# A change to a kernel

A Trainium2 kernel in raw Bass. Each change is traced through the code before it is run; then its result is given, and at the end why.

## The inputs

From the reference program:

~~~python
D_MODEL = 1024
BATCH = 1
SEQ = 512
DEPTH = 1
DEC_BATCH = 8
DEC_SEQ = 1
PAST_LEN = 4096
PAGE_SIZE = 128
D_MIX = D_MODEL
D_REC = D_MIX // 2
D_CONV = D_MIX - D_REC
REC_HEADS = 8
REC_HEAD_DIM = D_REC // REC_HEADS
REC_CONV_W = 4
RG_C = 8.0
CONF_CONV_W = 31
N_MEM = 256
XA_HEADS = 4
XA_HEAD_DIM = D_MODEL // XA_HEADS
N_EXPERTS = 64
TOP_K = 8
N_GROUPS = 8
TOPK_GROUPS = 4
D_EXPERT = D_MODEL // 4
D_SHARED = D_EXPERT
ROUTED_SCALE = 2.5
EXPERT_BLOCK = 128
LN_EPS = 1e-5
ALPHA = (2 * DEPTH) ** 0.25
BETA = (8 * DEPTH) ** -0.25
kernel_name = 'hymba_griffin_conformer_moe_decoder_step'
~~~

The reference program's inputs, by name, type and shape:

~~~text
x_prompt: float32 [1, 512, 1024]
x_sample: float32 [8, 1, 1024]
mem_prompt: float32 [1, 256, 1024]
state_rglru_h: float32 [1, 8, 512]
state_rglru_conv: float32 [1, 8, 3, 512]
state_dwconv: float32 [1, 8, 30, 512]
cache_mem_k: float32 [1, 8, 256, 4, 256]
cache_mem_v: float32 [1, 8, 256, 4, 256]
w_in: float32 [1, 1024, 2048]
b_in: float32 [1, 2048]
w_conv_a: float32 [1, 4, 512]
b_conv_a: float32 [1, 512]
w_rg_a: float32 [1, 8, 64, 64]
b_rg_a: float32 [1, 512]
w_rg_x: float32 [1, 8, 64, 64]
b_rg_x: float32 [1, 512]
rg_lambda: float32 [1, 512]
w_conv_b: float32 [1, 31, 512]
b_conv_b: float32 [1, 512]
ln_c_g: float32 [1, 512]
ln_c_b: float32 [1, 512]
w_out: float32 [1, 1024, 1024]
ln1_g: float32 [1, 1024]
ln1_b: float32 [1, 1024]
w_q: float32 [1, 1024, 1024]
w_k: float32 [1, 1024, 1024]
w_v: float32 [1, 1024, 1024]
w_o: float32 [1, 1024, 1024]
ln2_g: float32 [1, 1024]
ln2_b: float32 [1, 1024]
w_router: float32 [1, 1024, 64]
router_bias: float32 [1, 64]
w1_e: float32 [1, 64, 1024, 256]
w3_e: float32 [1, 64, 1024, 256]
w2_e: float32 [1, 64, 256, 1024]
w1_s: float32 [1, 1024, 256]
w3_s: float32 [1, 1024, 256]
w2_s: float32 [1, 256, 1024]
ln3_g: float32 [1, 1024]
ln3_b: float32 [1, 1024]
~~~

## The kernel

This version passes the check below. Parts that the changes do not touch are left out, as marked.

~~~python
from contextlib import ExitStack
import math
import concourse.bass as bass
from concourse import mybir
ALU = mybir.AluOpType
ACT = mybir.ActivationFunctionType
AX = mybir.AxisListType
F32 = mybir.dt.float32
I32 = mybir.dt.int32
U32 = mybir.dt.uint32
BF16 = mybir.dt.bfloat16
P = 128
D = 1024
KC = D // P
SEQ, NS = 512, 8
T = SEQ + NS
HALF = T // 2
RC = 4
TT = 5
N_MEM, XH, XD = 256, 4, 256
E, FE, TOPK = 64, 256, 8
WA, WB = 4, 31
ALPHA = 2.0 ** 0.25
EPS = 1e-5
RG_C = 8.0
ROUTED_SCALE = 2.5
CAP = 112
NROW = T * TOPK
FAR = 8192.0
ROUNDS = (T + CAP - 1) // CAP
NB = 8
PAR_SPEC = [("b_in", 16), ("w_conv_a", 16), ("b_conv_a", 4), ("b_rg_a", 4), ("b_rg_x", 4), ("rg_lambda", 4),
            ("b_conv_b", 4), ("ln_c_g", 4), ("ln_c_b", 4), ("ln1_g", 8), ("ln1_b", 8), ("ln2_g", 8), ("ln2_b", 8)]
PAR_AT = {}
# ... lines 35 to 38 left out
NPAR = _row
GROUPS = [(f"x{c}", "AV"[c % 2]) for c in range(KC)] + [("par", "V")]
# ... lines 41 to 46 left out
GROUPS += [(f"q{c}", "A") for c in range(KC)] + [("qs", "A")]
ATTENTION = ["sc0", "sc1", "sc2", "pt0", "sc3", "pt1", "pt2", "pt3", "o0", "o1", "o2", "o3", "o4", "o5", "o6", "o7",
             "ssT", "spT"]
GROUPS += [(name, "A") for name in ATTENTION]
GROUPS += [("osa", "A"), ("osb", "V"), ("osT", "A")]
GROUPS += [(f"xo{c}", "V") for c in range(KC)] + [("mean2", "V"), ("var2", "A")]
GROUPS += [("h1a", "A"), ("rt", "A")] + [(f"x2{t}", "A") for t in range(TT)]
GROUPS += [("h3a", "V"), ("h1b", "A"), ("h3b", "V"), ("rank", "V"), ("count", "V")]
GROUPS += [(f"so{t}", "V") for t in range(TT)]
GID = {name: g for g, (name, _) in enumerate(GROUPS)}
LAST_ORDER = [4, 0, 1, 2, 3]
PARTS = [(0, 5), (5, 8)]
POOL_ROWS = (0, 1)
PE_ROWS = [(2, 3, 4), (6, 7)]
DVE_ROWS = [(0,), (5,)]
PAIR = {f"so{t}": t % 3 for t in range(TT)}
A0, A1, A2, A3, A4 = 0, 4160, 8320, 12480, 16640
A_SIZE = A4 + 2080
def at_least(e, n):
    return not isinstance(e, int) or e >= n
def exists(e):
    return not isinstance(e, int) or e < E
def width(t):
    return P if t < TT - 1 else NS
def decoder_step(nc: bass.Bass, ins, outs):
    I = ins
    (o_yp, o_ys, o_hp, o_cap, o_cbp, o_mk, o_mv, o_hs, o_cas, o_cbs) = outs
    with ExitStack() as ctx:
        def sb(name, shape, dt=F32):
            return ctx.enter_context(nc.sbuf_tensor(name, shape, dt))
        def sem(name):
            return ctx.enter_context(nc.semaphore(name))
        x2_rows = nc.dram_tensor("x2_rows", [T, D], F32)
        q_rows = nc.dram_tensor("q_rows", [NS, D], F32)
        y_rows = nc.dram_tensor("y_rows", [NROW, D], F32)
        arena = sb("arena", [P, 3 * 8192])
        act_mem = sb("act_mem", [P, A_SIZE])
# ... lines 84 to 98 left out
        psum = ctx.enter_context(nc.psum_tensor("psum", [P, 4, D], F32))
        def rows(at, k):
            return act_mem[:, at:at + k * T].rearrange("p (k t) -> p k t", k=k)
        def halves(ap):
            return ap.rearrange("p (h t) -> p h t", h=2)
        def col(name, c):
            return par[:, PAR_AT[name] + c:PAR_AT[name] + c + 1]
        xT = rows(A0, KC)
        gT, uT = rows(A1, RC), rows(A1 + RC * T, RC)
        gluT, rT = rows(A2, RC), rows(A2 + RC * T, RC)
        cT, ucT = rows(A3, RC), rows(A3 + RC * T, RC)
# ... lines 110 to 116 left out
        tap_mem = kv_mem[:, 2048:4096].rearrange("p (b n) -> p b n", b=4)
# ... lines 118 to 156 left out
        R = [kv_mem[:, 2048 + 320 * n:2368 + 320 * n].rearrange("p (t e) -> p t e", t=TT) for n in range(6)]
# ... lines 158 to 177 left out
        y_in = [arena[:, 8192 * n:8192 * n + 8192].rearrange("p (j n) -> p j n", j=TOPK) for n in range(3)]
        def wb_tap(c, j):
            return wcb[:, j * RC + c:j * RC + c + 1]
        def wslot(n):
            return arena[:, 8192 * n:8192 * n + 8192].rearrange("p (k n) -> p k n", k=KC)
        def cache(n, b):
            return arena[:, 8192 * n + 2048 * b:8192 * n + 2048 * b + 2048].rearrange("p (m n) -> p m n", m=2)
        def ew(n):
            at = 6144 * n
            return (arena[:, at:at + 4096].rearrange("p (w k n) -> p w k n", w=2, k=KC),
                    arena[:, at + 4096:at + 6144].rearrange("p (k n) -> p k n", k=2))
# ... lines 189 to 211 left out
        s_v = sem("s_v")
        s_glu = sem("s_glu")
        s_uc = sem("s_uc")
        s_convb = sem("s_convb")
        s_convp = sem("s_convp")
        s_memc = sem("s_memc")
        s_tap = sem("s_tap")
# ... lines 219 to 248 left out
        s_rowv = sem("s_rowv")
# ... lines 250 to 271 left out
        s_ysum = sem("s_ysum")
# ... lines 273 to 277 left out
        def emptied(eng, g):
            who = GROUPS[g][1]
            n = sum(1 for _, w in GROUPS[:g + 1] if w == who)
            eng.wait_ge(s_emA if who == "A" else s_emV, n)
        def wait_out(eng, name):
            emptied(eng, GID[name])
        def wait_full(eng, name):
            eng.wait_ge(s_full, GID[name] + 1)
        def bank(name):
            return psum[:, PAIR.get(name, GID[name] % 4), :]
        def two(ap):
            return ap.rearrange("p (h n) -> p h n", h=2)[:, :, 0:HALF]
        def load_parameters(eng, spec, s):
            for name, k in spec:
                a = I[name][0]
                src = a.rearrange("j (c p) -> (j c) p", p=P) if name == "w_conv_a" else a.rearrange("(c p) -> c p", p=P)
                eng.dma_start(raw_par[PAR_AT[name]:PAR_AT[name] + k, :], src).then_inc(s, 16)
        block = ctx.enter_context(nc.Block())
        @block.sync
        def _(sp):
# ... lines 298 to 305 left out
            def big(n, slot, src):
                sp.dma_start(wslot(slot), src.rearrange("(k p) n -> p k n", p=P)).then_inc(s_load[n], 16)
            def big_cache(n, slot, src, b0):
                for b in range(4):
                    sp.dma_start(cache(slot, b), src[0, b0 + b].rearrange("(p m) h d -> p m (h d)", m=2)).then_inc(
                        s_load[n], 16)
# ... lines 312 to 357 left out
            def expert(n, e, s):
                wu, wd = ew(n)
                sp.dma_start(wu[:, 0], I["w1_e"][0, e].rearrange("(p k) n -> p k n", k=KC)).then_inc(s, 16)
                sp.dma_start(wu[:, 1], I["w3_e"][0, e].rearrange("(p k) n -> p k n", k=KC)).then_inc(s, 16)
                sp.dma_start(wd, I["w2_e"][0, e].rearrange("(k p) n -> p k n", p=P)).then_inc(s, 16)
# ... lines 363 to 384 left out
            for n, t in enumerate(LAST_ORDER):
                w = width(t)
                if n >= 3:
                    sp.wait_ge(s_rowv, n - 2)
                for q, (j0, j1) in enumerate(PARTS):
                    sp.dma_start(y_in[n % 3][0:w, j0:j1, :],
# ... lines 391 to 398 left out
        def _(gp):
# ... lines 400 to 406 left out
            gp.affine_select(out=ident[:, :], in_=ident[:, :], compare_op=ALU.not_equal, fill=1.0, base=0,
                             pattern=[[-1, P]], channel_multiplier=1).then_inc(s_const, 1)
            gp.memset(mean_d[:, :], 1.0 / D).then_inc(s_const, 1)
            gp.memset(mean_c[:, :], 1.0 / 512).then_inc(s_const, 1)
            gp.memset(ones[:, :], 1.0).then_inc(s_const, 1)
            gp.memset(eps_t[:, :], EPS).then_inc(s_const, 1)
            gp.memset(gate_w[:, :, :, :], 0.0).then_inc(s_gwz, 1)
            gp.wait_ge(s_gwz, 1)
            for m, name in enumerate(("w_rg_a", "w_rg_x")):
                for q in range(2):
                    gp.dma_start(gate_w[64 * q:64 * q + 64, m, :, 64 * q:64 * q + 64],
                                 I[name][0].rearrange("(c q) i j -> q i c j", q=2)[q]).then_inc(s_gw, 16)
            gp.dma_start(o_cas[0, :, 0:WA - 2, :], I["state_rglru_conv"][0, :, 1:WA - 1, :]).then_inc(s_stateout, 16)
            gp.dma_start(o_cbs[0, :, 0:WB - 2, :], I["state_dwconv"][0, :, 1:WB - 1, :]).then_inc(s_stateout, 16)
            gp.wait_ge(s_glu, RC)
            x, out, taps = gluT[:, RC - 1, :], cT[:, RC - 1, :], WB
            gp.tensor_scalar(out[:, 0:SEQ], x[:, 0:SEQ], wb_tap(RC - 1, taps - 1), col("b_conv_b", RC - 1),
                             ALU.mult, ALU.add).then_inc(s_convp, 1)
            for n in range(1, taps):
                gp.wait_ge(s_convp, n)
                gp.wait_ge(s_tap, n)
                gp.tensor_tensor(out[:, n:SEQ], out[:, n:SEQ], tap_mem[:, n % 4, 0:SEQ - n], ALU.add).then_inc(s_convp, 1)
            wait_full(gp, "ri3")
            gp.memset(tri, 1.0).then_inc(s_late, 1)
            gp.iota(slots, pattern=[[1, CAP]], base=0, channel_multiplier=0, allow_small_or_imprecise_dtypes=True).then_inc(s_late, 1)
            gp.wait_ge(s_late, 2)
            gp.affine_select(out=tri, in_=tri, compare_op=ALU.is_gt, fill=0.0, base=0, pattern=[[1, P]],
                             channel_multiplier=-1).then_inc(s_late, 1)
            wait_full(gp, "pt3")
            gp.memset(spread_p, 0.0).then_inc(s_zero, 1)
            wait_full(gp, "osT")
            gp.memset(rmask, 1.0).then_inc(s_late, 1)
            gp.memset(tri8, 1.0).then_inc(s_late, 1)
            gp.iota(row8, pattern=[[0, TT]], base=0, channel_multiplier=TOPK,
                    allow_small_or_imprecise_dtypes=True).then_inc(s_late, 1)
            gp.iota(tile8, pattern=[[TOPK * P, TT]], base=-int(FAR), channel_multiplier=0,
                    allow_small_or_imprecise_dtypes=True).then_inc(s_late, 1)
# ... lines 444 to 458 left out
            def gather(n, b, s):
                gp.indirect_dma_start(
                    out=xg[b][0:CAP, :], out_offset=None, in_=x2_rows[:, :],
                    in_offset=bass.IndirectOffsetOnAxis(ap=idx_x[0:CAP, n:n + 1], axis=0),
                    bounds_check=last_x, oob_is_err=False).then_inc(s, 16)
            def scatter(n, b, s):
                gp.indirect_dma_start(
                    out=y_rows[:, :], out_offset=bass.IndirectOffsetOnAxis(ap=idx_y[0:CAP, n:n + 1], axis=0),
                    in_=ys[0:CAP, b, :], in_offset=None,
                    bounds_check=last_y, oob_is_err=False).then_inc(s, 16)
            def g_step(e, n):
                gp.wait_ge(s_x2out, 16 * TT)
                gp.wait_ge(m_idx, e + 1)
                if at_least(e, 4):
                    gp.wait_ge(m_xt, e - 3)
                gp.sem_inc(m_go, 1)
                gather(n, n % 4, m_g[n % 4])
            def s_step(e, n):
                gp.wait_ge(m_ya, e + 1)
                gp.wait_ge(m_yv, e + 1)
                gp.sem_inc(m_go, 1)
                scatter(n, n % 2, m_s[n % 2])
# ... lines 481 to 525 left out
        def _(pe):
            def open_group(name):
                g = GID[name]
                if g >= 4:
                    emptied(pe, g - 4)
                return bank(name)
            def mm(out, lhsT, rhs, first, last):
                return pe.matmul(out, lhsT, rhs, start=first, stop=last)
            def wide(name, w, act, ks, before=None):
                ps = open_group(name)
                for n, k in enumerate(ks):
                    if before is not None:
                        before(k)
                    for h in range(2):
                        last = mm(ps[:, 512 * h:512 * h + HALF], w(k), act(k)[:, HALF * h:HALF * h + HALF],
                                  n == 0, n == len(ks) - 1)
                last.then_inc(s_full, 1)
            def turn(out, in_, n=P):
                return pe.transpose(out, in_, ident[0:n, 0:n])
            pe.wait_ge(s_const, 2)
# ... lines 546 to 553 left out
            pe.wait_ge(s_par, 16 * 8)
            pe.wait_ge(s_par2, 16 * (len(PAR_SPEC) - 8))
            pe.wait_ge(s_wcbl, 16)
            ps = open_group("par")
            turn(ps[:, 0:NPAR], raw_par[0:NPAR, :], NPAR)
            turn(ps[:, 512:512 + WB * RC], raw_wcb[0:WB * RC, :], WB * RC).then_inc(s_full, 1)
            def first_weights(k):
                wait_out(pe, f"x{k}")
                if k % 2 == 0:
                    pe.wait_ge(s_win[k // 2], 16 * 2)
# ... lines 564 to 595 left out
            def memory(names, w, s, first=0):
                pe.wait_ge(s, 16)
                for m, name in enumerate(names, first):
                    ps = open_group(name)
                    for k in range(KC):
                        for n in range(2):
                            last = mm(ps[:, 512 * n:512 * n + 512], memT[:, k, m * P:(m + 1) * P],
                                      w[:, k, 512 * n:512 * n + 512], k == 0, k == KC - 1)
                    last.then_inc(s_full, 1)
# ... lines 605 to 609 left out
            for c in range(RC):
                turn(ps[0:38, c * P:(c + 1) * P], uT[:, c, T - 38:T])
            for c in range(RC):
                last = turn(ps[0:38, 512 + c * P:512 + (c + 1) * P], gluT[:, c, T - 38:T])
            last.then_inc(s_full, 1)
            pe.wait_ge(s_gw, 16 * 4)
            pe.wait_ge(s_uc, 1)
            for m, name in enumerate(("ra", "ri")):
                for c in range(RC):
                    wide(f"{name}{c}", lambda k: gate_w[:, m, c, :], lambda k: ucT[:, c, :], range(1))
            norm_at = [0]
            def norm_mean(name, w, x, n):
                wide(name, lambda k: w[:, :], lambda k: x[:, k, :], range(n))
            def norm_var(name, w, sqs, n):
                wide(name, lambda k: w[:, :], lambda k: sqs[:, k, :], range(n),
                     before=lambda k: pe.wait_ge(s_sq, norm_at[0] + k + 1))
                norm_at[0] += n
            memory(("k0",), wslot(0), s_load[3])
            pe.wait_ge(s_convb, 1)
            pe.wait_ge(s_convp, WB)
            norm_mean("cmean", mean_c, cT, RC)
            memory(("k1",), wslot(0), s_load[3], 1)
            norm_var("cvar", mean_c, sq_c, RC)
            wait_out(pe, "k1")
            for g in range(2):
                ps = open_group(f"kt{g}")
                for c in range(4):
                    for m in range(2):
                        last = turn(ps[:, 256 * c + P * m:256 * c + P * m + P], k_tok[:, m, (4 * g + c) * P:(4 * g + c + 1) * P])
                last.then_inc(s_full, 1)
            pe.wait_ge(s_h, RC)
            ps = open_group("hlast")
            for c in range(RC):
                last = turn(ps[0:9, c * P:(c + 1) * P], ucT[:, c, SEQ - 1:T])
            last.then_inc(s_full, 1)
            pe.wait_ge(s_load[4], 16)
            def mixed(k):
                if k < RC:
                    pe.wait_ge(s_ya, k + 1)
                else:
                    pe.wait_ge(s_ln, k - RC + 1)
            for j in range(KC):
                wide(f"wo{j}", lambda k: wslot(1)[:, k, j * P:(j + 1) * P],
                     lambda k: gT[:, k, :] if k < RC else cT[:, k - RC, :], range(KC), before=mixed if j == 0 else None)
            wait_out(pe, "wo7")
            def value_half(name, n):
                ps = open_group(name)
                pe.wait_ge(s_memc, 1)
                for k in range(KC):
                    last = mm(ps[:, 0:512], memT_late[:, k, :], wslot(2)[:, k, 512 * n:512 * n + 512], k == 0, k == KC - 1)
                last.then_inc(s_full, 1)
# ... lines 661 to 666 left out
            for j in range(KC):
                wide(f"q{j}", lambda k: wslot(0)[:, k, j * P:(j + 1) * P], lambda k: xT[:, k, :], range(KC),
                     before=(lambda k: pe.wait_ge(s_ln, RC + k + 1)) if j == 0 else None)
            wait_out(pe, "q7")
            ps = open_group("qs")
# ... lines 672 to 674 left out
            def scores(t):
                ps = open_group(f"sc{t}")
                for h in range(XH):
                    for d in range(2):
                        last = mm(ps[:, XD * h:XD * h + XD], qT[:, 2 * h + d, t * P:(t + 1) * P], keyT[:, 2 * h + d, :],
                                  d == 0, d == 1)
                last.then_inc(s_full, 1)
            def turn_probs(t):
                pe.wait_ge(s_prob, t + 1)
                ps = open_group(f"pt{t}")
                for h in range(XH):
                    for m in range(2):
                        at = (2 * h + m) * P
                        last = turn(ps[:, at:at + P], probs[:, t % 2, h, m * P:(m + 1) * P])
                last.then_inc(s_full, 1)
            def prompt_out(j):
                ps = open_group(f"o{j}")
                if j == 0:
                    wait_out(pe, "pt3")
                for m in range(2):
                    last = mm(ps[:, 0:SEQ], v_tok[:, m, j * P:(j + 1) * P], prT[:, 2 * (j // 2) + m, 0:SEQ], m == 0, m == 1)
                last.then_inc(s_full, 1)
            def turn_sample_scores():
                ps = open_group("ssT")
                pe.wait_ge(s_ss, NS)
                for m in range(2):
                    last = turn(ps[0:32, m * P:(m + 1) * P], ss[:, m, :])
                last.then_inc(s_full, 1)
            def turn_sample_probs():
                ps = open_group("spT")
                pe.wait_ge(s_prob, 5)
                for m in range(2):
                    last = turn(ps[:, 32 * m:32 * m + 32], sp[:, m * P:(m + 1) * P], 32)
                last.then_inc(s_full, 1)
# ... lines 709 to 747 left out
            wide("h1a", lambda k: w1s[:, k, 0:P], lambda k: xT[:, k, :], range(KC),
                 before=lambda k: pe.wait_ge(s_ln, RC + KC + k + 1))
            pe.wait_ge(s_wr, 16)
            ps = open_group("rt")
# ... lines 752 to 781 left out
            def shared_out(t):
                w = width(t)
                if t >= 3:
                    wait_out(pe, f"so{t - 3}")
                ps = bank(f"so{t}")
                for k in range(2):
                    for n in range(2):
                        last = mm(ps[0:w, 512 * n:512 * n + 512], shT[:, k, t * P:t * P + w], w2s[:, k, 512 * n:512 * n + 512],
                                  k == 0, k == 1)
                last.then_inc(s_full, 1)
            pe.wait_ge(s_table, 1)
            def find(n, e):
                for t in range(TT):
                    last = mm(psum[0:CAP, 3, 512 * (n % 2):512 * (n % 2) + 6], onehot[:, n % 2, t, :], table[:, t, e, :],
                              t == 0, t == TT - 1)
                return last
            def turn_rows(n):
                for k in range(KC):
                    at = 512 * (k // 4) + CAP * (k % 4)
                    last = turn(psum[:, 1, at:at + CAP], xg[n % 4][0:CAP, k:D:KC], CAP)
                return last
            def up(b, part):
                wu, _ = ew(part)
                for j in range(4):
                    at = 512 * b + CAP * j
                    for k in range(KC):
                        last = mm(psum[:, 2, at:at + CAP], wu[:, j // 2, k, P * (j % 2):P * (j % 2) + P], xgT[:, b, k, :],
                                  k == 0, k == KC - 1)
                return last
            def down(b, part):
                _, wd = ew(part)
                for n in range(2):
                    for k in range(2):
                        last = mm(psum[0:CAP, 0, 512 * n:512 * n + 512], hidT[:, b, CAP * k:CAP * k + CAP],
                                  wd[:, k, 512 * n:512 * n + 512], k == 0, k == 1)
                return last
            def a_step(e, n):
                pe.wait_ge(m_oh, e + 1)
                if at_least(e, 2):
                    pe.wait_ge(m_idx, e - 1)
                find(n, e).then_inc(m_ip, 1)
            def b_step(e, n, gath):
                pe.wait_ge(m_g[n % 4], gath)
                if at_least(e, 1):
                    pe.wait_ge(m_xc, e)
                turn_rows(n).then_inc(m_xt, 1)
            def c_step(e, n, wait_w):
                pe.wait_ge(m_xc, e + 1)
                pe.wait_ge(s_w[n % 4], wait_w)
                if at_least(e, 2):
                    pe.wait_ge(m_hd, e - 1)
                up(n % 2, n % 4).then_inc(m_h, 1)
            def y_step(e, n):
                pe.wait_ge(m_hd, e + 1)
                if at_least(e, 1):
                    pe.wait_ge(m_ya, e)
                    pe.wait_ge(m_yv, e)
                down(n % 2, n % 4).then_inc(m_y, 1)
# ... lines 840 to 852 left out
            def step(e, k, i):
                c_step(e, k % NB, 48 * (2 * i + (k // 4 + 1)))
                if exists(e + 1):
                    b_step(e + 1, (k + 1) % NB, 16 * (2 * i + ((k + 1) // 4 + 1)))
                y_step(e - 1, (k - 1) % NB)
                if exists(e + 3):
                    a_step(e + 3, (k + 3) % NB)
            LAST = E // NB - 1
# ... lines 861 to 872 left out
                pe.wait_ge(m_yv, E)
                with pe.Fori(0, E * (ROUNDS - 1)) as i:
                    pe.wait_ge(f_sem["oh"], i + 1)
                    find(0, i % E).then_inc(f_sem["ip"], 1)
                    pe.wait_ge(f_sem["g"], 16 * i + 16)
                    turn_rows(0).then_inc(f_sem["xt"], 1)
                    pe.wait_ge(f_sem["xc"], i + 1)
                    pe.wait_ge(f_sem["w"], 48 * i + 48)
                    up(0, 0).then_inc(f_sem["h"], 1)
                    pe.wait_ge(f_sem["hd"], i + 1)
                    down(0, 0).then_inc(f_sem["y"], 1)
            pe.wait_ge(m_ya, E)
            pe.wait_ge(m_yv, E)
            for n, t in enumerate(LAST_ORDER):
                w = width(t)
                if n >= 4:
                    pe.wait_ge(s_rowv, n - 3)
                for q in range(2):
                    pe.wait_ge(s_yin[q][n % 3], 16 * (n // 3 + 1))
                    for j in PE_ROWS[q]:
                        for h in range(2):
                            last = mm(psum[0:w, n % 4, 512 * h:512 * h + 512], ident[0:w, 0:w],
                                      y_in[n % 3][0:w, j, 512 * h:512 * h + 512], j == 2, j == 7)
                last.then_inc(s_ysum, 1)
        @block.scalar
        def _(act):
            load_parameters(act, PAR_SPEC[:8], s_par)
            act.dma_start(raw_wcb[0:WB * RC, :], I["w_conv_b"][0].rearrange("j (c p) -> (j c) p", p=P)).then_inc(s_wcbl, 16)
            def empty(name, out, func=ACT.Copy, **kw):
                wait_full(act, name)
                act.activation(out, two(bank(name)), func, **kw).then_inc(s_emA, 1)
            for c in range(0, KC, 2):
                wait_full(act, f"x{c}")
                act.activation(xT[:, c, :], bank(f"x{c}")[:, 0:T], ACT.Copy).then_inc(s_emA, 1)
            wait_out(act, "par")
            act.activation(c8[:, 0, :], par[:, PAR_AT["rg_lambda"]:PAR_AT["rg_lambda"] + RC], ACT.Abs).then_inc(s_abs, 1)
            act.wait_ge(s_abs, 1)
            act.activation(c8[:, 1, :], c8[:, 0, :], ACT.Exp, scale=-1.0).then_inc(s_c8e, 1)
            for c in range(RC):
                empty(f"zv{c}", halves(gluT[:, c, :]), ACT.Identity, bias=col("b_in", 8 + c))
            for c in range(RC):
                empty(f"zs{c}", halves(rT[:, c, :]), ACT.Sigmoid, bias=col("b_in", 12 + c))
            def tap_products(ns):
                for n in ns:
                    if n > 4:
                        act.wait_ge(s_convp, n - 3)
                    act.activation(tap_mem[:, n % 4, 0:SEQ - n], gluT[:, RC - 1, 0:SEQ - n], ACT.Copy,
                                   scale=wb_tap(RC - 1, WB - 1 - n)).then_inc(s_tap, 1)
            for j in range(2 * RC):
                c = j % RC
                if j < RC:
                    empty(f"zu{c}", halves(uT[:, c, :]), ACT.Identity, bias=col("b_in", 4 + c))
                else:
                    empty(f"zg{c}", halves(gT[:, c, :]), ACT.Gelu_apprx_tanh, bias=col("b_in", c))
                if j == 0:
                    act.wait_ge(s_glu, RC)
                tap_products(range(4 * j + 1, min(4 * j + 5, WB)))
            for g in range(2):
                wait_full(act, f"mt{g}")
                act.activation(memT[:, 4 * g:4 * g + 4, :], bank(f"mt{g}").rearrange("p (c m) -> p c m", c=4), ACT.Copy).then_inc(s_emA, 1)
            act.wait_ge(s_convp, WB)
            wait_full(act, "v0")
            act.activation(v_tok[:, 0, :], bank("v0"), ACT.Copy).then_inc(s_emA, 1)
            wait_full(act, "tails")
            act.activation(tail[:, :, :], bank("tails")[0:38, :].rearrange("p (m n) -> p m n", m=2), ACT.Copy).then_inc(s_emA, 1)
            act.wait_ge(s_glu, RC)
            for c in range(RC):
                empty(f"ra{c}", halves(rT[:, c, :]), ACT.Sigmoid, bias=col("b_rg_a", c))
            wait_full(act, "tails")
            act.wait_ge(s_uc, 1)
            for c in range(RC):
                empty(f"ri{c}", halves(uT[:, c, :]), ACT.Sigmoid, bias=col("b_rg_x", c))
            act.wait_ge(s_c8, 1)
            act.wait_ge(s_convb, 1)
            wait_out(act, "ra3")
            for c in range(RC):
                act.activation(thT[:, c, :], rT[:, c, :], ACT.Tanh, scale=c8[:, 7, c:c + 1]).then_inc(s_tanh, 1)
            wait_full(act, "k0")
            act.activation(k_tok[:, 0, :], bank("k0"), ACT.Copy).then_inc(s_emA, 1)
            norm_at = [0]
            def norm_squares(x, sqs, n):
                for k in range(n):
                    act.wait_ge(s_sub, norm_at[0] + k + 1)
                    act.activation(sqs[:, k, :], x[:, k, :], ACT.Square).then_inc(s_sq, 1)
            def norm_root(var):
                empty(var, halves(rstd[:, :]), ACT.Sqrt, bias=eps_t[:, 0:1])
            def norm_gain(x, n, g, b, func):
                for k in range(n):
                    act.wait_ge(s_nrm, norm_at[0] + k + 1)
                    act.activation(x[:, k, :], x[:, k, :], func, bias=col(b, k), scale=col(g, k)).then_inc(s_ln, 1)
                norm_at[0] += n
            norm_squares(cT, sq_c, RC)
            wait_full(act, "k1")
            act.activation(k_tok[:, 1, :], bank("k1"), ACT.Copy).then_inc(s_emA, 1)
            for c in range(RC):
                act.wait_ge(s_srt, c + 1)
                act.activation(thT[:, c, :], thT[:, c, :], ACT.Sqrt, scale=-2.0).then_inc(s_root, 1)
            norm_root("cvar")
            act.wait_ge(s_h, RC)
            act.activation(memT_late, memT[:, :, P:2 * P], ACT.Copy).then_inc(s_memc, 1)
            act.wait_ge(s_memc, 1)
            for g in range(2):
                wait_full(act, f"kt{g}")
                act.activation(keyT[:, 4 * g:4 * g + 4, :], bank(f"kt{g}").rearrange("p (c m) -> p c m", c=4), ACT.Copy).then_inc(s_emA, 1)
            norm_gain(cT, RC, "ln_c_g", "ln_c_b", ACT.Silu)
            wait_full(act, "wo7")
            norm_squares(xT, sq, KC)
            wait_full(act, "v1a")
            act.activation(v_tok[:, 1, 0:512], bank("v1a")[:, 0:512], ACT.Copy).then_inc(s_emA, 1)
            norm_root("var1")
            norm_gain(xT, KC, "ln1_g", "ln1_b", ACT.Identity)
            wait_full(act, "v1b")
            act.activation(v_tok[:, 1, 512:1024], bank("v1b")[:, 0:512], ACT.Copy).then_inc(s_emA, 1)
            for c in range(KC):
                empty(f"q{c}", halves(qT[:, c, :]))
            act.wait_ge(s_kout, 16 * 2)
            wait_full(act, "qs")
            act.activation(q_s, bank("qs")[0:NS, :], ACT.Copy).then_inc(s_emA, 1)
            def softmax_exp(t):
                act.wait_ge(s_smax, t + 1)
                if t >= 2:
                    wait_full(act, f"pt{t - 2}")
                for h in range(XH):
                    last = act.activation(probs[:, t % 2, h, :], bank(f"sc{t}")[:, XD * h:XD * h + XD], ACT.Exp,
                                          bias=small[:, 4 + h:5 + h] if t % 2 == 0 else small[:, 12 + h:13 + h],
                                          scale=XD ** -0.5,
                                          accum_out=small[:, 16 + 4 * (t % 2) + h:17 + 4 * (t % 2) + h])
                    if h < XH - 1:
                        last.then_inc(s_ssum, 1)
                last.then_inc(s_emA, 1)
            def take_probs(t):
                wait_full(act, f"pt{t}")
                act.activation(prT[:, :, t * P:(t + 1) * P], bank(f"pt{t}").rearrange("p (k n) -> p k n", k=KC), ACT.Copy).then_inc(s_emA, 1)
            def take_out(j):
                wait_full(act, f"o{j}")
                act.activation(oT[:, j, 0:SEQ], bank(f"o{j}")[:, 0:SEQ], ACT.Copy).then_inc(s_emA, 1)
            for name in ATTENTION:
                if name == "ssT":
# ... lines 1011 to 1028 left out
            wait_full(act, "osa")
            act.activation(o_s, bank("osa")[0:NS, :], ACT.Copy).then_inc(s_emA, 1)
            wait_full(act, "osT")
            act.activation(oT[:, :, SEQ:T], bank("osT")[:, 0:64].rearrange("p (j b) -> p j b", j=KC), ACT.Copy).then_inc(s_emA, 1)
            norm_squares(xT, sq, KC)
            norm_root("var2")
# ... lines 1035 to 1040 left out
            for t in range(TT):
                w = width(t)
                wait_full(act, f"x2{t}")
                act.activation(base[0:w, t, :], bank(f"x2{t}")[0:w, :], ACT.Copy).then_inc(s_emA, 1)
                emptied(act, GID[f"x2{t}"])
                act.dma_start(x2_rows[t * P:t * P + w, :], base[0:w, t, :]).then_inc(s_x2out, 16)
            empty("h1b", halves(sh1[:, 1, :]), ACT.Silu)
            def xc(b):
                return act.activation(xgT[:, b, :, :].rearrange("p (h k) s -> p h (k s)", h=2),
                                      psum[:, 1, :].rearrange("p (h n) -> p h n", h=2)[:, :, 0:4 * CAP], ACT.Copy)
            def sl(b):
                return act.activation(silu[:, b, :], psum[:, 2, 512 * b:512 * b + 2 * CAP], ACT.Silu)
            def yh(b, n):
                return act.activation(ys[0:CAP, b, 0:512], psum[0:CAP, 0, 0:512], ACT.Copy, scale=picked[0:CAP, n, 1:2])
            def b_step(e, n):
                act.wait_ge(m_xt, e + 1)
                if at_least(e, 2):
                    act.wait_ge(m_h, e - 1)
                xc(n % 2).then_inc(m_xc, 1)
            def c_step(e, n):
                act.wait_ge(m_h, e + 1)
                if at_least(e, 2):
                    act.wait_ge(m_hd, e - 1)
                sl(n % 2).then_inc(m_sl, 1)
            def y_step(e, n, sc):
                act.wait_ge(m_y, e + 1)
                if sc is not None:
                    act.wait_ge(m_s[n % 2], sc)
                yh(n % 2, n).then_inc(m_ya, 1)
            def step(e, k, i, sc):
                c_step(e, k % NB)
                if exists(e + 1):
                    b_step(e + 1, (k + 1) % NB)
                y_step(e - 1, (k - 1) % NB, sc)
            LAST = E // NB - 1
# ... lines 1076 to 1105 left out
        def _(dve):
            count = [0]
            def chain(ins):
                count[0] += 1
                ins.then_inc(s_v, 1)
                return count[0]
            def link(ins):
                dve.wait_ge(s_v, chain(ins))
            for c in range(1, KC, 2):
                wait_full(dve, f"x{c}")
                dve.tensor_copy(xT[:, c, :], bank(f"x{c}")[:, 0:T]).then_inc(s_emV, 1)
            wait_full(dve, "par")
            link(dve.tensor_copy(par[:, :], bank("par")[:, 0:NPAR]))
            dve.tensor_copy(wcb[:, :], bank("par")[:, 512:512 + WB * RC]).then_inc(s_emV, 1)
            wait_full(dve, "st")
            link(dve.tensor_copy(h0t[:, :, :], bank("st")[:, 0:32].rearrange("p (c b) -> p c b", c=RC)))
# ... lines 1122 to 1141 left out
            def mult_add(out, in0, w, in1):
                return dve.scalar_tensor_tensor(out, in0, w, in1, ALU.mult, ALU.add)
            def conv_sample(x, state, out, taps, wtap, wrow, bias, c):
                link(dve.tensor_scalar(out[:, c, SEQ:T], x[:, c, SEQ:T], wtap(taps - 1), bias, ALU.mult, ALU.add))
                pr = cprod[:, :, 0:taps - 1]
                link(dve.tensor_tensor(pr, state[:, c, :].rearrange("p (b j) -> p b j", b=NS), wrow, ALU.mult))
                link(dve.tensor_reduce(csum, pr, AX.X, ALU.add))
                return dve.tensor_tensor(out[:, c, SEQ:T], out[:, c, SEQ:T], csum, ALU.add)
            def conv_prompt(x, out, taps, wtap, bias, chunks):
                done = {}
                for c in chunks:
                    done[c] = chain(dve.tensor_scalar(out[:, c, 0:SEQ], x[:, c, 0:SEQ], wtap(c, taps - 1), bias(c),
                                                      ALU.mult, ALU.add))
                for s in range(1, taps):
                    for c in chunks:
                        dve.wait_ge(s_v, done[c])
                        done[c] = chain(mult_add(out[:, c, s:SEQ], x[:, c, 0:SEQ - s], wtap(c, taps - 1 - s),
                                                 out[:, c, s:SEQ]))
                dve.wait_ge(s_v, count[0])
            def wa_tap(c, j):
                return col("w_conv_a", j * RC + c)
            def wb_row(c):
                return wcb[:, c:(WB - 1) * RC:RC].unsqueeze(1).broadcast_to([P, NS, WB - 1])
            def wa_row(c):
                a = PAR_AT["w_conv_a"]
                return par[:, a + c:a + (WA - 1) * RC:RC].unsqueeze(1).broadcast_to([P, NS, WA - 1])
            wait_out(dve, "cb")
            for c in range(RC):
                wait_out(dve, f"zs{c}")
                dve.tensor_tensor(gluT[:, c, :], gluT[:, c, :], rT[:, c, :], ALU.mult).then_inc(s_glu, 1)
            dve.wait_ge(s_glu, RC)
            for c in range(RC):
                link(conv_sample(gluT, cbT, cT, WB, lambda j: wb_tap(c, j), wb_row(c), col("b_conv_b", c), c))
            conv_prompt(gluT, cT, WB, wb_tap, lambda c: col("b_conv_b", c), range(0, 2))
            for c in range(RC):
                wait_out(dve, f"zu{c}")
            for c in range(RC):
                link(conv_sample(uT, caT, ucT, WA, lambda j: wa_tap(c, j), wa_row(c), col("b_conv_a", c), c))
            conv_prompt(uT, ucT, WA, wa_tap, lambda c: col("b_conv_a", c), range(RC))
            dve.tensor_copy(csum[:, 0:1], csum[:, 0:1]).then_inc(s_uc, 1)
            conv_prompt(gluT, cT, WB, wb_tap, lambda c: col("b_conv_b", c), range(2, 3))
            dve.tensor_copy(csum[:, 0:1], csum[:, 0:1]).then_inc(s_convb, 1)
            done = {}
            th, a, b, d = ([m[:, c, :] for c in range(RC)] for m in (thT, rT, uT, ucT))
            for c in range(RC):
                wait_out(dve, f"ri{c}")
                done[c] = chain(dve.tensor_tensor(b[c], b[c], d[c], ALU.mult))
            def per_chunk(op):
                for c in range(RC):
                    dve.wait_ge(s_v, done[c])
                    done[c] = chain(op(c))
            for c in range(RC):
                dve.wait_ge(s_v, done[c])
                dve.wait_ge(s_tanh, c + 1)
                done[c] = chain(dve.tensor_scalar(d[c], th[c], -1.0, 1.0, ALU.mult, ALU.add))
            per_chunk(lambda c: dve.reciprocal(d[c], d[c]))
            per_chunk(lambda c: dve.scalar_tensor_tensor(a[c], th[c], 1.0, d[c], ALU.add, ALU.mult))
            per_chunk(lambda c: dve.tensor_tensor(th[c], th[c], d[c], ALU.mult))
            for c in range(RC):
                dve.wait_ge(s_v, done[c])
                dve.scalar_tensor_tensor(th[c], a[c], 1.0, th[c], ALU.add, ALU.mult).then_inc(s_srt, 1)
            def norm_mean(mean, x, n):
                wait_full(dve, mean)
                for k in range(n):
                    ins = dve.tensor_tensor(halves(x[:, k, :]), halves(x[:, k, :]), two(bank(mean)), ALU.subtract)
                    if k < n - 1:
                        ins.then_inc(s_sub, 1)
                    else:
                        ins.then_inc(s_emV, 1)
                        emptied(dve, GID[mean])
                        dve.sem_inc(s_sub, 1)
            def norm_scale(var, x, n):
                wait_out(dve, var)
                link(dve.reciprocal(rstd[:, :], rstd[:, :]))
                for k in range(n):
                    dve.tensor_tensor(x[:, k, :], x[:, k, :], rstd[:, :], ALU.mult).then_inc(s_nrm, 1)
# ... lines 1218 to 1224 left out
            for c in range(RC):
                dve.wait_ge(s_v, done[c])
                dve.tensor_tensor(h[c][:, SEQ:T], h[c][:, SEQ:T], b[c][:, SEQ:T], ALU.add).then_inc(s_h, 1)
            for c in range(RC):
                dve.wait_ge(s_h, c + 1)
# ... lines 1230 to 1235 left out
            def residual(name, k):
                wait_full(dve, name)
                dve.scalar_tensor_tensor(halves(xT[:, k, :]), halves(xT[:, k, :]), ALPHA, two(bank(name)),
                                         ALU.mult, ALU.add).then_inc(s_emV, 1)
                wait_out(dve, name)
                if k > 0:
                    first = xT[:, 0, :] if k == 1 else xsum[:, 0, :]
                    ins = dve.tensor_tensor(xsum[:, 0, :], first, xT[:, k, :], ALU.add)
                    if k < KC - 1:
                        link(ins)
                    else:
                        ins.then_inc(s_xsum, 1)
            for k in range(KC):
                residual(f"wo{k}", k)
            norm_mean("mean1", xT, KC)
            norm_scale("var1", xT, KC)
            def softmax_max(t):
                o = 8 * (t % 2)
                wait_full(dve, f"sc{t}")
                link(dve.tensor_reduce(small[:, o:o + 4], bank(f"sc{t}").rearrange("p (h m) -> p h m", h=XH), AX.X, ALU.max))
                dve.tensor_scalar(small[:, o + 4:o + 8], small[:, o:o + 4], -XD ** -0.5, None, ALU.mult).then_inc(s_smax, 1)
            def softmax_scale(t):
# ... lines 1258 to 1264 left out
                for h in range(XH):
                    pr = probs[:, t % 2, h, :]
                    ins = dve.tensor_scalar(pr, pr, small[:, 27 + h:28 + h], None, ALU.mult)
                    if h < XH - 1:
                        chain(ins)
                ins.then_inc(s_prob, 1)
            def sample_scores(b):
                if b % 4 == 0:
# ... lines 1273 to 1276 left out
                for m in range(2):
                    for h in range(XH):
                        ins = dve.tensor_tensor_reduce(junk, kc[:, m, XD * h:XD * h + XD], q_all[:, b, XD * h:XD * h + XD],
                                                       1.0, 0.0, ALU.mult, ALU.add, ss[:, m, 4 * b + h:4 * b + h + 1])
                        if (m, h) != (1, XH - 1):
                            link(ins)
                ins.then_inc(s_ss, 1)
                dve.wait_ge(s_ss, b + 1)
            softmax_max(0)
# ... lines 1286 to 1363 left out
            def gated(name, j):
                wait_full(dve, name)
                wait_out(dve, "h1" + name[2])
                dve.tensor_tensor(halves(shT[:, j, :]), halves(sh1[:, j, :]), two(bank(name)), ALU.mult).then_inc(s_emV, 1)
# ... lines 1368 to 1379 left out
            def shared_sum(t):
                w = width(t)
                wait_full(dve, f"so{t}")
                wait_out(dve, f"x2{t}")
                dve.wait_ge(s_x2out, 16 * TT)
                dve.scalar_tensor_tensor(base[0:w, t, :], base[0:w, t, :], ALPHA, bank(f"so{t}")[0:w, :],
                                         ALU.mult, ALU.add).then_inc(s_emV, 1)
            def oh(n, e, numbers):
                return dve.tensor_tensor(onehot[:, n % 2, :, :], place[:, :, bass.ds(e, 1)].broadcast_to([P, TT, CAP]),
                                         numbers.unsqueeze(1).broadcast_to([P, TT, CAP]), ALU.is_equal)
            def indices(n, s, base_count):
                at = 512 * (n % 2)
                dve.tensor_reduce(picked[0:CAP, n, :], psum[0:CAP, 3, at:at + 6].rearrange("p (v c) -> p v c", v=2), AX.X,
                                  ALU.add).then_inc(s, 1)
                dve.wait_ge(s, base_count + 1)
                dve.tensor_scalar(idx_y[0:CAP, n:n + 1], picked[0:CAP, n, 0:1], FAR, None, ALU.add).then_inc(s, 1)
                dve.wait_ge(s, base_count + 2)
                return dve.tensor_scalar(idx_x[0:CAP, n:n + 1], idx_y[0:CAP, n:n + 1], 3, None, ALU.logical_shift_right)
            def hd(b):
                return dve.tensor_tensor(hidT[:, b, :], silu[:, b, :], psum[:, 2, 512 * b + 2 * CAP:512 * b + 4 * CAP], ALU.mult)
            def yh(b, n):
                return dve.tensor_scalar(ys[0:CAP, b, 512:1024], psum[0:CAP, 0, 512:1024], picked[0:CAP, n, 1:2], None, ALU.mult)
            def oh_step(e, n):
                if at_least(e, 2):
                    dve.wait_ge(m_ip, e - 1)
                oh(n, e, slots).then_inc(m_oh, 1)
            def i_step(e, n, sc):
                dve.wait_ge(m_ip, e + 1)
                if sc is not None:
                    dve.wait_ge(m_s[n % 2], sc)
                indices(n, m_iv, 2 * e).then_inc(m_idx, 1)
            def c_step(e, n):
                dve.wait_ge(m_sl, e + 1)
                if at_least(e, 2):
                    dve.wait_ge(m_y, e - 1)
                hd(n % 2).then_inc(m_hd, 1)
            def y_step(e, n, sc):
                dve.wait_ge(m_y, e + 1)
                if sc is not None:
                    dve.wait_ge(m_s[n % 2], sc)
                yh(n % 2, n).then_inc(m_yv, 1)
# ... lines 1421 to 1436 left out
            def step(e, k, i, sc, si):
                c_step(e, k % NB)
                y_step(e - 1, (k - 1) % NB, sc)
                if exists(e + 3):
                    i_step(e + 3, (k + 3) % NB, si)
                if exists(e + 5):
                    oh_step(e + 5, (k + 5) % NB)
            LAST = E // NB - 1
# ... lines 1445 to 1469 left out
                    dve.wait_ge(f_sem["ip"], i + 1)
                    indices(0, f_sem["iv"], 3 * i + 1).then_inc(f_sem["idx"], 1)
                    dve.wait_ge(f_sem["sl"], i + 1)
                    hd(0).then_inc(f_sem["hd"], 1)
                    dve.wait_ge(f_sem["y"], i + 1)
                    yh(0, 0).then_inc(f_sem["yv"], 1)
            dve.wait_ge(s_lnw, 32)
            for m, t in enumerate(LAST_ORDER):
                w = width(t)
                x = base[0:w, t, :]
                for q in range(2):
                    if q == 0:
                        dve.wait_ge(s_ypool, m + 1)
                    else:
                        dve.wait_ge(s_yin[q][m % 3], 16 * (m // 3 + 1))
                    for j in DVE_ROWS[q]:
                        link(dve.tensor_tensor(x, x, y_in[m % 3][0:w, j, :], ALU.add))
                dve.wait_ge(s_ysum, m + 1)
                dve.tensor_tensor(x, x, psum[0:w, m % 4, :], ALU.add).then_inc(s_rowv, 1)
                dve.wait_ge(s_rowv, m + 1)
                for n in range(2):
                    link(dve.bn_stats(st6[0:w, n, :], base[0:w, t, 512 * n:512 * n + 512]))
                dve.bn_aggr(small[0:w, 34:36], st6[0:w, :, :]).then_inc(s_var, 1)
                dve.wait_ge(s_var, m + 1)
                dve.wait_ge(s_sd, m + 1)
                link(dve.reciprocal(small[0:w, 37:38], small[0:w, 36:37]))
                link(dve.scalar_tensor_tensor(x, x, small[0:w, 34:35], ln3g[0:w, :], ALU.subtract, ALU.mult))
                dve.scalar_tensor_tensor(x, x, small[0:w, 37:38], ln3b[0:w, :], ALU.mult, ALU.add).then_inc(s_res, 1)
_INS = ['x_prompt', 'x_sample', 'mem_prompt', 'state_rglru_h', 'state_rglru_conv', 'state_dwconv', 'cache_mem_k',
        'cache_mem_v', 'w_in', 'b_in', 'w_conv_a', 'b_conv_a', 'w_rg_a', 'b_rg_a', 'w_rg_x', 'b_rg_x', 'rg_lambda',
        'w_conv_b', 'b_conv_b', 'ln_c_g', 'ln_c_b', 'w_out', 'ln1_g', 'ln1_b', 'w_q', 'w_k', 'w_v', 'w_o', 'ln2_g',
        'ln2_b', 'w_router', 'router_bias', 'w1_e', 'w3_e', 'w2_e', 'w1_s', 'w3_s', 'w2_s', 'ln3_g', 'ln3_b']
_OUTS = [(1, 512, 1024), (8, 1, 1024), (1, 1, 512), (1, 1, 3, 512), (1, 1, 30, 512), (1, 1, 256, 4, 256),
         (1, 1, 256, 4, 256), (1, 8, 512), (1, 8, 3, 512), (1, 8, 30, 512)]
def kernel(**inputs):
# ... lines 1505 to 1508 left out
    nc = _bacc.Bacc("TRN2", target_bir_lowering=False, num_devices=1)
    arrays, ins = {}, {}
    for name in _INS:
        a = _np.ascontiguousarray(inputs[name])
        arrays[f"in_{name}_dram"] = a
        ins[name] = nc.dram_tensor(f"in_{name}_dram", a.shape, _mybir.dt.from_np(a.dtype), kind="ExternalInput").ap()
    outs = [nc.dram_tensor(f"out_{i}_dram", shape, _mybir.dt.float32, kind="ExternalOutput").ap()
# ... lines 1516 to 1520 left out
~~~

## The check

Each version is built for the chip and then run in the instruction-level simulator with its race detector on. The run must end, and the outputs must be finite and agree with the reference within bounds. A version can fail by a data race, a semaphore race, a deadlock, NaN or inf, wrong values, a read of memory that it has not written, or a refusal by the build. The simulator fills memory that was never written with NaN and refuses most reads of bytes that still belong to an earlier tile. The race detector takes semaphore waits and drains, with what follows from them, as order. Queue order serves between TensorE's matmuls and transposes, except in the row-tile case below; on another engine it does not order a compute instruction's write after an earlier compute instruction's read, whatever the distance. It also counts as data races, when nothing orders them, two engines on one PSUM bank and 32-partition quadrant, reads included; two matmuls from different row tiles of one tiling mode into one bank and quadrant; and two Pool instructions in which different Q7 cores both read or both write the same 16 partitions, the cores being counted from each operand's start partition. A wait on an engine's compute instruction covers its earlier compute instructions. Most reads of SBUF or PSUM bytes last written under another tensor's name are refused, padding included.

## Change 1, to the kernel above

~~~diff
--- before.py
+++ after.py
@@ -59,7 +59,9 @@
 POOL_ROWS = (0, 1)
 PE_ROWS = [(2, 3, 4), (6, 7)]
 DVE_ROWS = [(0,), (5,)]
+SMALL_ROWS = [(0, 2, 3, 4), (5, 6, 7)]
 PAIR = {f"so{t}": t % 3 for t in range(TT)}
+POOL_CHUNKS = (3, 2)
 A0, A1, A2, A3, A4 = 0, 4160, 8320, 12480, 16640
 A_SIZE = A4 + 2080
 def at_least(e, n):
@@ -419,13 +421,15 @@
             gp.dma_start(o_cas[0, :, 0:WA - 2, :], I["state_rglru_conv"][0, :, 1:WA - 1, :]).then_inc(s_stateout, 16)
             gp.dma_start(o_cbs[0, :, 0:WB - 2, :], I["state_dwconv"][0, :, 1:WB - 1, :]).then_inc(s_stateout, 16)
             gp.wait_ge(s_glu, RC)
-            x, out, taps = gluT[:, RC - 1, :], cT[:, RC - 1, :], WB
-            gp.tensor_scalar(out[:, 0:SEQ], x[:, 0:SEQ], wb_tap(RC - 1, taps - 1), col("b_conv_b", RC - 1),
-                             ALU.mult, ALU.add).then_inc(s_convp, 1)
-            for n in range(1, taps):
-                gp.wait_ge(s_convp, n)
-                gp.wait_ge(s_tap, n)
-                gp.tensor_tensor(out[:, n:SEQ], out[:, n:SEQ], tap_mem[:, n % 4, 0:SEQ - n], ALU.add).then_inc(s_convp, 1)
+            for turn, c in enumerate(POOL_CHUNKS):
+                x, out = gluT[:, c, :], cT[:, c, :]
+                gp.tensor_scalar(out[:, 0:SEQ], x[:, 0:SEQ], wb_tap(c, WB - 1), col("b_conv_b", c),
+                                 ALU.mult, ALU.add).then_inc(s_convp, 1)
+                for n in range(1, WB):
+                    product = turn * (WB - 1) + n - 1
+                    gp.wait_ge(s_convp, turn * WB + n)
+                    gp.wait_ge(s_tap, product + 1)
+                    gp.tensor_tensor(out[:, n:SEQ], out[:, n:SEQ], tap_mem[:, product % 4, 0:SEQ - n], ALU.add).then_inc(s_convp, 1)
             wait_full(gp, "ri3")
             gp.memset(tri, 1.0).then_inc(s_late, 1)
             gp.iota(slots, pattern=[[1, CAP]], base=0, channel_multiplier=0, allow_small_or_imprecise_dtypes=True).then_inc(s_late, 1)
@@ -626,7 +630,7 @@
                 norm_at[0] += n
             memory(("k0",), wslot(0), s_load[3])
             pe.wait_ge(s_convb, 1)
-            pe.wait_ge(s_convp, WB)
+            pe.wait_ge(s_convp, len(POOL_CHUNKS) * WB)
             norm_mean("cmean", mean_c, cT, RC)
             memory(("k1",), wslot(0), s_load[3], 1)
             norm_var("cvar", mean_c, sq_c, RC)
@@ -885,6 +889,8 @@
             pe.wait_ge(m_yv, E)
             for n, t in enumerate(LAST_ORDER):
                 w = width(t)
+                if w < P:
+                    continue
                 if n >= 4:
                     pe.wait_ge(s_rowv, n - 3)
                 for q in range(2):
@@ -912,12 +918,15 @@
                 empty(f"zv{c}", halves(gluT[:, c, :]), ACT.Identity, bias=col("b_in", 8 + c))
             for c in range(RC):
                 empty(f"zs{c}", halves(rT[:, c, :]), ACT.Sigmoid, bias=col("b_in", 12 + c))
-            def tap_products(ns):
-                for n in ns:
-                    if n > 4:
-                        act.wait_ge(s_convp, n - 3)
-                    act.activation(tap_mem[:, n % 4, 0:SEQ - n], gluT[:, RC - 1, 0:SEQ - n], ACT.Copy,
-                                   scale=wb_tap(RC - 1, WB - 1 - n)).then_inc(s_tap, 1)
+            def tap_products(products):
+                for product in products:
+                    turn, n = product // (WB - 1), product % (WB - 1) + 1
+                    c = POOL_CHUNKS[turn]
+                    if product >= 4:
+                        before = product - 4
+                        act.wait_ge(s_convp, before // (WB - 1) * WB + before % (WB - 1) + 2)
+                    act.activation(tap_mem[:, product % 4, 0:SEQ - n], gluT[:, c, 0:SEQ - n], ACT.Copy,
+                                   scale=wb_tap(c, WB - 1 - n)).then_inc(s_tap, 1)
             for j in range(2 * RC):
                 c = j % RC
                 if j < RC:
@@ -926,11 +935,12 @@
                     empty(f"zg{c}", halves(gT[:, c, :]), ACT.Gelu_apprx_tanh, bias=col("b_in", c))
                 if j == 0:
                     act.wait_ge(s_glu, RC)
-                tap_products(range(4 * j + 1, min(4 * j + 5, WB)))
+                n_products = len(POOL_CHUNKS) * (WB - 1)
+                tap_products(range(n_products * j // (2 * RC), n_products * (j + 1) // (2 * RC)))
             for g in range(2):
                 wait_full(act, f"mt{g}")
                 act.activation(memT[:, 4 * g:4 * g + 4, :], bank(f"mt{g}").rearrange("p (c m) -> p c m", c=4), ACT.Copy).then_inc(s_emA, 1)
-            act.wait_ge(s_convp, WB)
+            act.wait_ge(s_convp, len(POOL_CHUNKS) * WB)
             wait_full(act, "v0")
             act.activation(v_tok[:, 0, :], bank("v0"), ACT.Copy).then_inc(s_emA, 1)
             wait_full(act, "tails")
@@ -1179,7 +1189,6 @@
                 link(conv_sample(uT, caT, ucT, WA, lambda j: wa_tap(c, j), wa_row(c), col("b_conv_a", c), c))
             conv_prompt(uT, ucT, WA, wa_tap, lambda c: col("b_conv_a", c), range(RC))
             dve.tensor_copy(csum[:, 0:1], csum[:, 0:1]).then_inc(s_uc, 1)
-            conv_prompt(gluT, cT, WB, wb_tap, lambda c: col("b_conv_b", c), range(2, 3))
             dve.tensor_copy(csum[:, 0:1], csum[:, 0:1]).then_inc(s_convb, 1)
             done = {}
             th, a, b, d = ([m[:, c, :] for c in range(RC)] for m in (thT, rT, uT, ucT))
@@ -1482,10 +1491,15 @@
                         dve.wait_ge(s_ypool, m + 1)
                     else:
                         dve.wait_ge(s_yin[q][m % 3], 16 * (m // 3 + 1))
-                    for j in DVE_ROWS[q]:
-                        link(dve.tensor_tensor(x, x, y_in[m % 3][0:w, j, :], ALU.add))
-                dve.wait_ge(s_ysum, m + 1)
-                dve.tensor_tensor(x, x, psum[0:w, m % 4, :], ALU.add).then_inc(s_rowv, 1)
+                    rows_here = (DVE_ROWS if w == P else SMALL_ROWS)[q]
+                    for j in rows_here:
+                        ins = dve.tensor_tensor(x, x, y_in[m % 3][0:w, j, :], ALU.add)
+                        if w == P or j != SMALL_ROWS[1][-1]:
+                            link(ins)
+                if w == P:
+                    dve.wait_ge(s_ysum, m)
+                    ins = dve.tensor_tensor(x, x, psum[0:w, m % 4, :], ALU.add)
+                ins.then_inc(s_rowv, 1)
                 dve.wait_ge(s_rowv, m + 1)
                 for n in range(2):
                     link(dve.bn_stats(st6[0:w, n, :], base[0:w, t, 512 * n:512 * n + 512]))
~~~

### Trace

1. The hunks in order.
 - Constants: adds `SMALL_ROWS` and `POOL_CHUNKS = (3, 2)`.
 - Pool convolution: now covers chunks 3 and 2. Touches `cT`, `gluT`, `tap_mem`, `s_convp`, `s_tap`.
 - TensorE before `cmean`: the `s_convp` target goes from 31 to 62.
 - TensorE final sums: the 8-row tile is skipped. Touches `s_ysum` and the PSUM slots `n % 4`.
 - ScalarE: `tap_products` renumbered from taps to products 0..59, spread over eight trips.
 - ScalarE before `v0`: target 62.
 - DVE: the chunk-2 `conv_prompt` is removed between two `csum` copies.
 - DVE final loop: the small tile adds rows itself, the `s_ysum` target becomes `m`, and `s_rowv` moves to a shared `ins`.

2. Pool counts. Turn 0: `tensor_scalar` raises `s_convp` to 1, then n=1..30 raise it to 31. Turn 1: `tensor_scalar` raises it to 32. At n=1 the wait is `turn * WB + n` = 32, so the in-place read of `cT[:, 2]` follows its write. A middle trip, n=15 of turn 1, has product 44, waits for 46 and `s_tap` 45, and reads slot 0. The last, n=30, has product 59, waits for 61 and `s_tap` 60, reads slot 3, and leaves 62. Does the turn-1 `tensor_scalar`, which has no wait in front, clash with turn 0's last add? It writes `cT[:, 2]` and reads `gluT[:, 2]`, while that add touches `cT[:, 3]` and `tap_mem`, so the bytes are disjoint. All operands are SBUF, which Pool can reach.

3. ScalarE slot reuse. Product 4 waits `0 + 0 + 2` = 2, which is the add that consumed product 0. Product 30 overwrites slot 2, last filled by product 26, and waits 26 + 2 = 28; the add with n=27 makes 28. Product 34 has before=30 and waits 31 + 0 + 2 = 33, which is turn 1's n=1. Product 59 has before=55, giving 31 + 25 + 2 = 58, which is turn 1's n=26, product 55. The count holds across the turn boundary.

4. Trip bounds of `60 * j // 8`: 0, 7, 15, 22, 30, 37, 45, 52, 60. All products are issued once. At j=0 the `act.wait_ge(s_glu, RC)` stands before the first product, so both chunks of `gluT` are written. `wb_tap(2, 30 - n)` lies in `wcb`, written before `wait_out(act, "par")`.

5. Can ScalarE and Pool wait on each other for ever? Pool at product p needs `s_tap` p+1; ScalarE at product p needs Pool to have done p-4. Pool waits on nothing else after `s_glu`, and ScalarE's `empty` calls need only TensorE groups, so the pair advances. ScalarE's later wait for 62 comes after all 60 products.

6. Consumers of chunk 2. `norm_mean("cmean", mean_c, cT, RC)` on TensorE now waits for 62, which covers Pool's final write of chunk 2. DVE subtracts from `cT` after `wait_full(dve, mean)`, which follows from that. DVE's `conv_sample` writes `cT[:, c, SEQ:T]`, disjoint from Pool's `0:SEQ`. Which buffers share the arena with chunk 2, and whether some left-out wait names `s_convp`, is in omitted lines.

7. The removed block and the waits that went with it. Before, the DVE queue held
 `dve.tensor_copy(csum[:, 0:1], csum[:, 0:1]).then_inc(s_uc, 1)`, then `conv_prompt(..., range(2, 3))`, then `dve.tensor_copy(csum[:, 0:1], csum[:, 0:1]).then_inc(s_convb, 1)`. The convolution held `dve.wait_ge(s_v, done[c])` thirty times and ended in `dve.wait_ge(s_v, count[0])`. Those are waits on DVE instructions issued after the first copy, so they covered the first copy too, and the second copy was ordered behind it.

8. After the change the two copies are adjacent. The first reads and writes `csum[:, 0:1]` and increments only `s_uc`. The second reads and writes the same bytes. Is there a wait between them? The `dve.wait_ge(s_v, count[0])` that ends the `uT` convolution stands before the first copy and covers nothing of it. No DVE line there waits on `s_uc`, and no drain is printed. `done = {}` is Python only.

9. Does queue order close it? The check takes semaphore waits and drains as order and, for compute instructions, lets queue order serve only between TensorE's matmuls and transposes, except in the row-tile case; these are on the Vector engine. The Trainium skill's VectorE page states that the pipeline flush after each op does not make a same-engine read-after-write safe, and that a semaphore or an intervening op is what removes the stale read. Here the read of the second copy follows the write of the first with neither, and its write follows the first copy's read as well. This is an unordered pair on `csum`, present on every schedule. The values would survive, since each copy writes back what it read, but the accesses are still unordered.

10. Final loop, TensorE side. `LAST_ORDER` starts with tile 4, so n=0 has w=8 and is skipped. `s_ysum` then becomes 1 at n=1 and 4 at n=4. DVE waits `s_ysum` >= m for m=1..4: the counts match. At n=4 the slot is 0, unused by n=0; the wait `s_rowv` 1 is harmless.

11. Final loop, DVE side for m=0. Rows 0, 2, 3, 4 follow `s_ypool` 1, and rows 5, 6, 7 follow `s_yin[1][0]` 16. With `POOL_ROWS = (0, 1)`, row 0 would hold the Pool sum of 0 and 1, so each of eight rows is counted once; the Pool line itself is left out. Rows 0 to 6 are linked; row 7 is not linked but carries `s_rowv`, and `dve.wait_ge(s_rowv, 1)` follows. For m>=1 rows 0 and 5 are linked before the PSUM add, which carries `s_rowv`. The reuse of `y_in` slot 0 at n=3 waits `s_rowv` 1, after every m=0 read. This closes.

12. Weighing. The Pool and ScalarE counts, the TensorE skip and the small-tile sum all hold. One fault remains: the two back-to-back in-place copies of `csum[:, 0:1]` on DVE have lost the `s_v` waits that stood between them. It is certain, not dependent on timing, and is reached well before the final loop. The forecast is a data race reported on `csum`.

Verdict before the run: it fails with a data race (chance of passing: 7 in 100).

### Result

The version failed with a data race.

~~~text
RaceCondition: Single-core race (core 0)
READ(act_mem) without proper synchronization with prior op WRITE(act_mem) which is DVE instruction #150, but this READ is only synchronized with DVE instructions through #149.
Prior Instruction I-5145 : DVE TensorCopy wait:S[s_v]>=137 out=[dt.float32@act_mem_set+16880:[[18720, 128], [1, 1]]] in=[dt.float32@act_mem_set+16880:[[18720, 128], [1, 1]]]  update:S[s_uc]++1
Current Instruction I-5146 : DVE TensorCopy out=[dt.float32@act_mem_set+16880:[[18720, 128], [1, 1]]] in=[dt.float32@act_mem_set+16880:[[18720, 128], [1, 1]]]  update:S[s_convb]++1
  Fi
~~~

## Trying a fix

Steps 7 to 9 found it. DVE instruction #150, I-5145, is the copy that raises `s_uc`; I-5146, raising `s_convb`, reads the same `csum` word in `act_mem`. The wait `s_v` >= 137 precedes #150, hence cover only through #149. A wait on `s_uc` is needed between them.

~~~diff
--- before.py
+++ after.py
@@ -1190,4 +1190,5 @@
             conv_prompt(uT, ucT, WA, wa_tap, lambda c: col("b_conv_a", c), range(RC))
             dve.tensor_copy(csum[:, 0:1], csum[:, 0:1]).then_inc(s_uc, 1)
+            dve.wait_ge(s_uc, 1)
             dve.tensor_copy(csum[:, 0:1], csum[:, 0:1]).then_inc(s_convb, 1)
             done = {}
~~~

The first copy raises `s_uc` to 1, so the new wait orders both the read and the write of the second copy after it. DVE is the printed source of that count and needs nothing else, so no deadlock follows. The Pool and final-loop counts hold on paper. The remaining risk is a left-out line that still waits for 31 on `s_convp`, or reuses chunk 2 early. Chance of passing: 84 in 100.

The patched version passed the check.

The run confirms that the wait on `s_uc` orders the two copies, and that no second fault stops the simulated run; the patched version was not run on a chip. The patch cures the fault with real order and keeps Pool's chunk 2 and the final loop. "A wait on `s_uc` is needed" is too strict: a drain between them is order too.

## Why change 1 failed

The check's rule decides: waits and drains make order, and queue order does not serve on VectorE. Before the change, the convolution's waits on later DVE instructions covered the first copy.

The Trainium skill's VectorE page makes the hazard real in kind. Here each copy writes back what it read, so a stale read gives the same value: by the code only the checker objects (chip not run).

The trace in hindsight. Steps 7 to 9 decided it.

Step 11 is false in "Rows 0 to 6 are linked": `SMALL_ROWS` gives rows 0, 2, 3, 4, 5 and 6, six links, and DVE does not add row 1. Step 5 says that Pool "waits on nothing else after `s_glu`", but each add also waits on Pool's own `s_convp`; Pool's earlier instructions satisfy those waits, so its conclusion stands.

The patched version keeps both the two-chunk Pool convolution and the final-loop changes and passes. That supports the counts of steps 2 to 5 and the final loop of steps 10 and 11 on the simulator.

Step 6 misnames the buffer: by `rows`, `cT` and `gluT` lie in `act_mem`, not in `arena`. What else shares chunk 2's bytes is in left-out lines; the passing run reported no conflict there.

To carry over. When a block is removed from an engine's queue, check whether its waits were the only order between instructions before it and after it that share bytes, even signal-only in-place copies on VectorE.
